# A change to a kernel

A Trainium2 kernel in raw Bass. Each change is traced through the code before it is run; then its result is given, and at the end why.

## The inputs

From the reference program:

~~~python
D_MODEL = 1024
BATCH = 1
SEQ = 512
DEPTH = 2
DEC_BATCH = 8
DEC_SEQ = 1
PAST_LEN = 1024
PAGE_SIZE = 128
HEAD_DIM = 64
ROT_DIM = HEAD_DIM // 4
ROPE_THETA = 500000.0
NSA_HEADS = 8
NSA_GROUPS = 2
NSA_HPG = NSA_HEADS // NSA_GROUPS
CMP_STRIDE = 16
CMP_BLOCK = 2 * CMP_STRIDE
SEL_BLOCK = 64
TOP_N = 16
WINDOW = 512
SB_HEADS = 4
FOX_HEADS = 4
FORGET_BIAS_INIT = 3.0
Q_BLOCK = 128
NSA_W = NSA_HEADS * HEAD_DIM
NSA_KV_W = NSA_GROUPS * HEAD_DIM
SB_W = SB_HEADS * HEAD_DIM
FOX_W = FOX_HEADS * HEAD_DIM
N_IN = NSA_W + 6 * NSA_KV_W + 3 * NSA_HEADS + 3 * SB_W + 3 * FOX_W + FOX_HEADS + 3 * D_MODEL
D_FF = ((8 * D_MODEL + 3 * 256 - 1) // (3 * 256)) * 256
SEL_FORCE_SCORE = 1.0e4
NEG_INF = -1.0e30
RMS_EPS = 1e-6
kernel_name = 'nsa_stickbreak_fox_hybrid_step'
~~~

The reference program's inputs, by name, type and shape:

~~~text
x_prompt: float32 [1, 512, 1024]
x_sample: float32 [8, 1, 1024]
cache_nsa_cmp_kv: float32 [2, 80, 128, 2, 2, 64]
cache_nsa_sel_kv: float32 [2, 80, 128, 2, 2, 64]
cache_sb_kv: float32 [2, 80, 128, 2, 4, 64]
cache_fox_kv: float32 [2, 80, 128, 2, 4, 64]
cache_fox_logf: float32 [2, 80, 128, 4]
state_nsa_win_kv: float32 [2, 8, 512, 2, 2, 64]
page_table: int32 [8, 8]
norm_mix_g: float32 [2, 1024]
norm_ffn_g: float32 [2, 1024]
norm_final_g: float32 [1024]
w_in: float32 [2, 1024, 5916]
b_forget: float32 [2, 4]
cmp_pos: float32 [2, 32, 64]
w_cmp_k: float32 [2, 2048, 64]
w_cmp_v: float32 [2, 2048, 64]
w_up_nsa: float32 [2, 512, 1024]
w_up_sb: float32 [2, 256, 1024]
w_up_fox: float32 [2, 256, 1024]
w_out: float32 [2, 1024, 1024]
w_ffn_gate: float32 [2, 1024, 2816]
w_ffn_up: float32 [2, 1024, 2816]
w_ffn_down: float32 [2, 2816, 1024]
~~~

## The kernel

This version passes the check below. Parts that the changes do not touch are left out, as marked.

~~~python
import concourse.bass as bass
from concourse import mybir
from contextlib import ExitStack
import numpy as np
P = 128
D = 1024
KD = D // P
SEQ, NS = 512, 8
T = SEQ + NS
H2 = T // 2
TT = SEQ // P
DEPTH = 2
PAST, PAGE = 1024, 128
NPG = PAST // PAGE
# ... lines 15 to 34 left out
NATV = (SELV, WINV, SBV, SBV + 1, FXV, FXV + 1)
# ... lines 36 to 57 left out
USLOTS = 6
NKU = UNITS.index(("selv", 0, 0))
KSTEPS = {"cmp": 2, "selk": 2, "wink": 1, "fxk": 2, "sbk": 2}
UT = (4, 5, 6, 7, 12, 13, 14, 15)
# ... lines 62 to 68 stand in the diff
STEPS = ([(("selk", b, 0), ("selk", b + 4, 0), j) for b in range(4) for j in range(2)]
         + [(("wink", b, 0), ("wink", b + 4, 0), 0) for b in range(4)]
         + [(("fxk", b, h), ("sbk", b, h), j) for b in range(NS) for h in range(2) for j in range(2)])
# ... lines 72 to 132 left out
def u_dmas(u):
    return {"cmp": 4, "selk": 8, "selv": 8, "wink": 1, "winv": 1}.get(u[0], 4)
# ... lines 135 to 141 stand in the diff
             kc_own=2, ck_ev=1, cvt_ps=1, cvt_ev=1,
             kt_ps=ksteps, kt_ev=ksteps, kt_ea=CMPT, cs_ps=16, cs_ev=8, cvs_ps=2, cvs_ev=2,
# ... lines 144 to 147 left out
             sc_ps=1, sc_nm=1, sc_exp=1, sc_p=1, pg_ps=1, drop=1, snew=3, s_ev=4, s_nm=3, s_exp=3, s_p=3,
             zt_ps=1, z_abs=1, z_sp=1, zc_ps=1, z_w=1, z_sum=1, dg=3,
# ... lines 150 to 156 stand in the diff
    ALU, ACT, AX = mybir.AluOpType, mybir.ActivationFunctionType, mybir.AxisListType
    PER = layer_counts()
    ctx = ExitStack()
    with ctx:
        def sb(name, shape, dt=f32):
            return ctx.enter_context(nc.sbuf_tensor(name, shape, dt))
        xT = sb("xT", [P, KD, T])
        hT = sb("hT", [P, KD, T])
        PT = sb("PT", [P, NT, T])
        ring = sb("ring", [P, RING, 4096])
        ARENA = 6500
        arena = sb("arena", [P, ARENA])
        units = sb("units", [P, USLOTS, 1024])
        vnat = sb("vnat", [P, len(NATV), TT, P])
# ... lines 171 to 191 left out
        posT = sb("posT", [P, DEPTH, STRIDE])
# ... lines 193 to 197 left out
        pc = sb("pc", [64, 64])
        pgb = sb("pgb", [64, 72])
# ... lines 200 to 205 stand in the diff
        ps = ctx.enter_context(nc.psum_tensor("ps", [P, 8, 512], f32))
        def ar(at, *shape):
            n = int(np.prod(shape))
            v = arena[:, at:at + n]
            if len(shape) == 1:
                return v
            names = "abcd"[:len(shape)]
            return v.rearrange(f"p ({' '.join(names)}) -> p {' '.join(names)}", **dict(zip(names, shape)))
        posn = ar(5120, DEPTH, P)[0:STRIDE]
        sq, rs, rinv = ar(0, 2, T), ar(2 * T, T), ar(3 * T, T)
# ... lines 216 to 223 left out
        SS, PTs, SW, PTw = ar(0, 1025), ar(1028, NPG, 64), ar(1544, 513), ar(2060, 4, 64)
        SF, PTf = ar(2320, 1025), ar(3348, NPG, 32)
        za, zsp, zw = ar(3604, 256), ar(3860, 256), ar(4116, NPG, 32)
        acc = ar(0, 256)
        ZS = arena[64:96, 0:1024]
        LFP = ar(4880, 512)[0:NS * NPG]
        KT = [ar(5396, 2, 512), ar(2320, 2, 512)]
        dg = ar(4372, 3, 64)[0:64]
# ... lines 232 to 246 stand in the diff
            return hT[:, 4 * (l // 2):4 * (l // 2) + 4, l % 2 * H2:(l % 2 + 1) * H2]
        def merged(l):
            first = UT[4 * (l // 2)]
            return PT[:, first:first + 4, l % 2 * H2:(l % 2 + 1) * H2]
# ... lines 251 to 256 stand in the diff
        def C(name, rows=P):
            a, n = CONST[name]
# ... lines 259 to 265 left out
        sems = {}
# ... lines 267 to 286 left out
        def at(eng, name, l, n):
            assert n >= 1, name
            return count(eng, l, PER[name], n + CREDIT.get(name, 0) + BASE.get(name, 0))
# ... lines 290 to 329 left out
        def half(ap):
            return ap.rearrange("p (h t) -> p h t", h=2)
        def pair(b):
            return ps[:, b:b + 2, 0:H2]
        block = ctx.enter_context(nc.Block())
        @block.sync
        def _(sp):
            dma = sp.dma_start
            dma(cst[:, :], A["consts"][:, 0:NKEEP]).then_inc(sems["const_in"], 16)
            dma(hT[:, :, :].rearrange("p a b -> p (a b)")[:, 0:NCONST - NKEEP], A["consts"][:, NKEEP:NCONST]).then_inc(sems["const_in"], 16)
            dma(ar(0, TT, D), A["x_prompt"][0].rearrange("(t p) d -> p t d", p=P)).then_inc(sems["const_in"], 16)
            dma(ar(TT * D, D)[0:NS], A["x_sample"].rearrange("b s d -> (b s) d")).then_inc(sems["const_in"], 16)
            with nc.allow_non_contiguous_dma(reason="norm gains and biases: a few kilobytes, once"):
# ... lines 343 to 345 left out
                dma(gam[:, 2 * DEPTH, :], A["norm_final_g"].rearrange("(k p) -> p k", p=P)).then_inc(sems["const_in"], 16)
# ... lines 347 to 398 left out
            def load_unit(l, n):
# ... lines 400 to 402 left out
                slot, sem = units[:, n % USLOTS, :], sems[f"u{n % USLOTS}"]
# ... lines 404 to 418 left out
                def free():
                    sp.wait_ge(sems[src[0]], at(sp, src[0], Layer(0 if m >= 0 else -1), src[1]))
                if kind == "fxk" and h == 1:
                    first = page(b * NPG)
# ... lines 423 to 432 left out
                else:
# ... lines 434 to 439 left out
                    first = page(b * NPG + h * k)
# ... lines 441 to 462 left out
            sp.wait_ge(sems["win_dma"], 16 * DEPTH)
        @block.tensor
        def _(pe):
            mm = nc.tensor.matmul
            def tp(o, i, n):
                return nc.tensor.transpose(o, i, ident[0:n, 0:n])
# ... lines 469 to 471 left out
            for k in range(KD):
                if k >= 2:
                    pe.wait_ge(sems["x_upd"], k - 1)
                for t in range(TT):
                    tp(ps[:, 2 * (k % 2), t * P:(t + 1) * P], ar(0, TT, D)[:, t, k * P:(k + 1) * P], P)
                tp(ps[:, 2 * (k % 2) + 1, 0:NS], ar(TT * D, D)[0:NS, k * P:(k + 1) * P], NS).then_inc(sems["xt_ps"], 1)
# ... lines 478 to 480 left out
            def norm(l, w):
                pe.wait_ge(sems["x_upd"], count(pe, l, PER["x_upd"], w * KD + KD - 2))
                for k in range(KD):
                    pe.wait_ge(sems["sq_ready"], at(pe, "sq_ready", l, w * KD + k + 1))
                    mm(ps[:, 0, 0:H2], C("ones")[:, 0:P], sq[:, k % 2, 0:H2], start=k == 0, stop=k == KD - 1)
                    mm(ps[:, 1, 0:H2], C("ones")[:, 0:P], sq[:, k % 2, H2:T], start=k == 0, stop=k == KD - 1).then_inc(sems["sq_used"], 1)
# ... lines 487 to 493 left out
            def project(l):
                def post(i):
                    pe.wait_ge(sems["proj_ev"], at(pe, "proj_ev", l, i + 1))
                    if i in ROPE:
# ... lines 498 to 503 left out
                        mm(ps[:, 5, 0:H2], rot, PT[:, i, H2:T], start=True, stop=True).then_inc(sems["rot_ps"], 1)
                def nat(i):
# ... lines 506 to 512 left out
                    for t in range(TT):
                        last = tp(ps[:, 6 + n % 2, t * P:(t + 1) * P], PT[:, i, t * P:(t + 1) * P], P)
                    last.then_inc(sems["nat_ps"], 1)
                for i in range(NT):
                    c = i // 4 if i < 8 else 2 if i < 10 else 3 + (i - 10) // 4
                    w = weights_in(pe, l, ("in", c)).rearrange("p (k n) -> p k n", k=KD)
# ... lines 519 to 529 stand in the diff
                        for t in range(TT):
                            for k in range(KD):
                                mm(ps[:, 5, 264 + 28 * t:292 + 28 * t], hT[:, k, t * P:(t + 1) * P], w[:, k, 256:284], start=k == 0, stop=k == KD - 1)
                        for k in range(KD):
                            last = mm(ps[0:NS, 4, 264:292], hT[:, k, SEQ:T], w[:, k, 256:284], start=k == 0, stop=k == KD - 1)
# ... lines 535 to 552 left out
            def compress(l):
# ... lines 554 to 585 left out
                for q in range(4):
# ... lines 587 to 593 left out
                    if q == 0:
                        pe.wait_ge(sems["ck_ev"], at(pe, "ck_ev", l, 1))
                        tp(ps[0:NCP, 1, 0:P], ckP[:, 1, 0:NCP], P).then_inc(sems["cvt_ps"], 1)
# ... lines 597 to 750 left out
            def score_s(l, i):
# ... lines 752 to 756 left out
                lo, hi = slice(0, 32), slice(32, 64)
                if kind == "fxk":
                    bank, first, qa, qb = 6 + h, b == 0 and j == 0, qf[:, j, b, :], qs[:, j, b, :]
                else:
                    bank, first, qa, qb = 6 + j, b == 0, qn[:, b, lo], qn[:, b + 4, hi]
# ... lines 762 to 848 left out
            def seven(l, g, w1, w2, ws, base, x, t, free):
                def product(bank, w, a, first=False):
                    for k in range(KD // 2):
                        last = mm(ps[:, bank, 0:H2], w[:, k, :], a[:, k, :], start=first and k == 0, stop=True, skip_group_check=True)
                    return last
                def ready(name, n):
                    pe.wait_ge(sems[name], at(pe, name, l, n))
                lo, hi = slice(0, P), slice(P, 2 * P)
                for q in range(2):
                    free("a", q)
                    product(3 * q, w1[q][:, :, lo], x(0), True).then_inc(sems["f_1"], 1)
                for q in range(2):
                    free("b", q)
                    product(3 * q + 1, w2[q][:, :, lo], x(2), True).then_inc(sems["f_11"], 1)
                for q in range(2):
                    ready("t_sum", base + 1)
                    ready("w_sum", 4 * (g + q) + 1)
                    free("d", q)
                    product(3 * q + 2, ws[q][0], t[0], True)
                for q in range(2):
                    ready("t_sum", base + 2)
                    ready("w_sum", 4 * (g + q) + 3)
                    ready("c_1", g + q + 1)
                    product(3 * q, ws[q][1], t[1]).then_inc(sems["f_u"], 1)
                for q in range(2):
                    ready("t_sum", base + 3)
                    ready("c_u", g + q + 1)
                    product(3 * q, ws[q][2], t[2]).then_inc(sems["f_22"], 1)
                for q in range(2):
                    ready("t_sum", base + 4)
                    ready("c_3", g + q + 1)
                    product(3 * q, w2[q][:, :, hi], t[3]).then_inc(sems["f_21"], 1)
                for q in range(2):
                    ready("w_sum", 4 * (g + q) + 4)
                    ready("d_22", g + q + 1)
                    product(3 * q + 2, ws[q][3], x(3)).then_inc(sems["f_12"], 1)
            def merge(l):
# ... lines 886 to 893 left out
                for hf in range(2):
# ... lines 895 to 905 left out
                    for br in range(3):
                        w1, w2 = halves(weights_in(pe, l, ("mg", hf, br)), KD)
                        i = 3 * hf + br
                        def free(bank, q):
# ... lines 910 to 920 left out
                for hf in range(2):
                    w1, w2 = halves(weights_in(pe, l, ("out", hf)), KD)
                    def free(bank, q):
                        if hf:
                            pe.wait_ge(sems["x_upd"], at(pe, "x_upd", l, (1 if bank == "a" else 3) + q))
# ... lines 926 to 928 left out
                        elif bank == "b":
                            wait("u_ready", 8)
                            wait("d_11", 2 * NMG - 1 + q)
                        else:
                            wait("d_12", 2 * NMG - 1 + q)
                    seven(l, 2 * (NMG + hf), w1, w2, [[MS[q][0], MS[q][1], w1[q][:, :, P:2 * P], MS[q][2]] for q in range(2)], 4, merged, OT_, free)
            def ffn(l):
                lo, hi = slice(0, P), slice(P, 2 * P)
# ... lines 937 to 958 stand in the diff
                        if m >= 1:
                            pe.wait_ge(sems[name], at(pe, name, l, m))
                    w1, w2 = (weights_in(pe, l, ("down", n, h))[:, 0:NK * 256].rearrange("p (k n) -> p k n", k=NK) if not h else
                              ring[:, CHUNKS.index(("down", n, h)) % RING, 0:NK * 256].rearrange("p (k n) -> p k n", k=NK) for h in range(2))
                    got("r_7", n)
                    if n == 0:
                        pe.wait_ge(sems["hid"], at(pe, "hid", l, 4 * (NK // 2 + 1)))
                    long(a, w1[:, :, lo], hidden(0)).then_inc(sems["p_1"], 1)
                    weights_in(pe, l, ("down", n, 1))
                    got("r_2", n)
# ... lines 969 to 992 stand in the diff
                project(l)
                compress(l)
                attend(l)
                merge(l)
                norm(l, 1)
# ... lines 998 to 1004 stand in the diff
                    tp(ps[:, 4 + 2 * (k % 2), t * P:(t + 1) * P], hT[:, k, t * P:(t + 1) * P], P)
                tp(ps[0:NS, 5 + 2 * (k % 2), 0:P], hT[:, k, SEQ:T], P).then_inc(sems["y_ps"], 1)
        @block.scalar
        def _(act):
            fn = nc.scalar.activation
# ... lines 1010 to 1015 stand in the diff
                    if k >= 2:
# ... lines 1017 to 1023 stand in the diff
                         SBK: ("sb", 0), SBK + 1: ("sb", P), SBV: ("sb", 256), SBV + 1: ("sb", 256 + P),
                         FXK: ("fox", 0), FXK + 1: ("fox", P), FXV: ("fox", 256), FXV + 1: ("fox", 256 + P)}
                def store(n):
                    t = NAT[n]
                    act.wait_ge(sems["nat_ev"], at(act, "nat_ev", l, n + 1))
                    src = vnat[:, NATV.index(t), :, :] if t in NATV else rows(knat[:, NATK.index(t), :])
# ... lines 1030 to 1038 left out
                def gates():
                    act.wait_ge(sems["gate_ev"], at(act, "gate_ev", l, 1))
                    fn(gnat[:, :, 0:24], gnat[:, :, 0:24], ACT.Sigmoid)
                    fn(gsmp[:, 0:24], gsmp[:, 0:24], ACT.Sigmoid).then_inc(sems["gate_sig"], 1)
                    fn(lft[:, :, :], lfn[:, :, :], ACT.Abs)
                    fn(lfst[:, :], lfs[:, :], ACT.Abs).then_inc(sems["lf_abs"], 1)
# ... lines 1045 to 1048 left out
                    fn(lfst[:, :], lfst[:, :], ACT.Ln, bias=1.0).then_inc(sems["lf_ln"], 1)
                stored = 0
                for i in range(NT):
                    act.wait_ge(sems["proj_ps"], at(act, "proj_ps", l, i + 1))
                    fn(half(PT[:, i, :]), pair(2 * (i % 2)), ACT.Copy, scale=SCALE if i in QTILES else 1.0).then_inc(sems["proj_ev"], 1)
# ... lines 1054 to 1094 left out
            def link(ins):
                acts[0] += 1
                ins.then_inc(sems["act_chain"], 1)
                act.wait_ge(sems["act_chain"], count(act, layer[0], ACT_CHAIN, acts[0]))
# ... lines 1099 to 1107 left out
            def turn(l, n, hh):
# ... lines 1109 to 1114 left out
                if SOFT[u][1] == "cmp":
                    fn(PTb[0:NCP, 0, 0, i * P:(i + 1) * P], ps[0:NCP, 2, 0:P], ACT.Copy).then_inc(sems["pt_ev_a"], 1)
# ... lines 1117 to 1119 left out
            def values(l, u):
                idx, br = SOFT[u]
                if br in ("win", "fox"):
                    act.wait_ge(sems["pv_done"], at(act, "pv_done", l, 2 * u + 2))
                    fn(PT[:, idx if idx < 4 else FXQ + idx - 4, 0:SEQ], ps[:, 3, :], ACT.Copy).then_inc(sems["o_ev"], 1)
            zp = ps[:, 0:3, :].rearrange("p b c -> p (b c)")[:, 0:1280]
            def stick(l, hd):
# ... lines 1127 to 1133 left out
                fn(zt, zt, ACT.Ln, bias=1.0).then_inc(sems["sb_ln"], 1)
            def behind(l, hd):
# ... lines 1136 to 1138 left out
                fn(wb, zp, ACT.Exp).then_inc(sems["sb_w"], 1)
# ... lines 1140 to 1151 left out
            def zs(l, part):
# ... lines 1153 to 1157 left out
                elif part == 3:
                    act.wait_ge(sems["z_sum"], at(act, "z_sum", l, 1))
                    fn(zw[:, :, :].rearrange("p j c -> p (j c)"), za, ACT.Exp).then_inc(sems["z_w"], 1)
# ... lines 1161 to 1164 left out
            def merge(l):
                for hf in range(2):
                    for m in range(12):
# ... lines 1168 to 1170 left out
                        fn(half(UP[:, m, :]), pair(2 * ((m + 3 * hf) % 4)), ACT.Copy).then_inc(sems["mt_ev"], 1)
                    for br in range(3):
                        i = 3 * hf + br
                        def copies(name, made, f, t):
                            for q in range(2):
# ... lines 1176 to 1178 left out
                                fn(MG[:, q, f, t * H2:(t + 1) * H2], ps[:, 3 * q, 0:H2], ACT.Copy).then_inc(sems[made], 1)
                        def sigmoid(name, f, t):
                            for q in range(2):
                                to = MG[:, q, f, t * H2:(t + 1) * H2]
                                act.wait_ge(sems[name], at(act, name, l, 2 * i + q + 1))
                                fn(to, ps[:, 3 * q, 0:H2] if name == "f_21" else to, ACT.Sigmoid).then_inc(sems["sig"], 1)
# ... lines 1185 to 1191 left out
            def ffn(l):
                def copies(name, j, made, m):
                    for q in range(2):
                        act.wait_ge(sems[name], at(act, name, l, (0 if name in ("d_11", "d_12") else 2 * NOUT) + 2 * (NMG + j) + q + 1))
                        fn(FT[:, (m, (4, 5, None, 6)[m])[q]], ps[:, 3 * q, 0:H2], ACT.Copy).then_inc(sems[made], 1)
                def silu(name, j, m):
                    act.wait_ge(sems[name], at(act, name, l, (0 if name in ("d_11", "d_12") else 2 * NOUT) + 2 * (NMG + j) + 1))
                    fn(FT[:, m], ps[:, 0, 0:H2] if name == "f_21" else FT[:, m], ACT.Silu).then_inc(sems["silu"], 1)
                for j in range(NF // 2):
                    if j:
                        act.wait_ge(sems["hid"], at(act, "hid", l, 4 * j))
# ... lines 1203 to 1221 left out
            act.wait_ge(sems["y_ev"], KD)
            act.dma_start(out["y_prompt"][0].rearrange("(t p) d -> p t d", p=P), PT[:, 0:8, :].rearrange("p a b -> p (a b)")[:, 0:4096]
                          .rearrange("p (t d) -> p t d", t=TT)).then_inc(sems["y_dma"], 16)
            act.dma_start(out["y_sample"].rearrange("b s d -> (b s) d"), PT[0:NS, 8:10, :].rearrange("p a b -> p (a b)")[:, 0:D]).then_inc(sems["y_dma"], 16)
            act.wait_ge(sems["y_dma"], 32)
            act.wait_ge(sems["out_dma"], DEPTH * PER["out_dma"])
        @block.gpsimd
        def _(pool):
            with pool.Fori(0, DEPTH) as i0:
# ... lines 1231 to 1246 left out
                lo, hi = slice(0, P), slice(P, 2 * P)
                for i, ch in enumerate([("mg", hf, br) for hf in range(2) for br in range(3)] + [("out", hf) for hf in range(2)]):
                    w = weights_in(pool, l, ch).rearrange("p (k q n) -> p k q n", k=KD, q=2)
                    for q in range(2):
                        g = 2 * i + q
                        a11, a12, a21, a22 = (w[:, 0:4, q, lo], w[:, 4:8, q, lo], w[:, 0:4, q, hi], w[:, 4:8, q, hi])
                        s1, s2, s4 = MS[q]
# ... lines 1254 to 1258 left out
                        tt(s1, a21, a22, ALU.add).then_inc(sems["w_sum"], 1)
                        pool.wait_ge(sems["w_sum"], at(pool, "w_sum", l, 4 * g + 1))
                        apart(pool)
                        tt(a21, a11, a21, ALU.subtract).then_inc(sems["w_sum"], 1)
                        tt(s2, s1, a11, ALU.subtract).then_inc(sems["w_sum"], 1)
                        pool.wait_ge(sems["w_sum"], at(pool, "w_sum", l, 4 * g + 3))
                        apart(pool)
                        if i:
                            pool.wait_ge(sems["f_12"], at(pool, "f_12", l, g - 1))
                            apart(pool)
                        tt(s4, a12, s2, ALU.subtract).then_inc(sems["w_sum"], 1)
                pool.wait_ge(sems["f_12"], at(pool, "f_12", l, 2 * (NMG + NOUT)))
                apart(pool)
                for j in range(NF // 2):
                    w = weights_in(pool, l, ("ffn", j)).rearrange("p (q k n) -> p q k n", q=2, k=KD)
# ... lines 1274 to 1282 stand in the diff
                        pool.wait_ge(sems["w_sum"], at(pool, "w_sum", l, 8 * (NMG + NOUT) + 4 * g + 1))
                        apart(pool)
                        tt(s2, s1, a11, ALU.subtract).then_inc(sems["w_sum"], 1)
                        pool.wait_ge(sems["w_sum"], at(pool, "w_sum", l, 8 * (NMG + NOUT) + 4 * g + 3))
                        apart(pool)
                        tt(s4, a12, s2, ALU.subtract).then_inc(sems["w_sum"], 1)
                for n in range(4):
                    w1, w2 = (weights_in(pool, l, ("down", n, h))[:, 0:NK * 256].rearrange("p (k n) -> p k n", k=NK) for h in range(2))
                    a11, a12, a21, a22 = w1[:, :, lo], w2[:, :, lo], w1[:, :, hi], w2[:, :, hi]
                    if n == 0:
                        pool.wait_ge(sems["f_12"], at(pool, "f_12", l, NG))
                    else:
                        pool.wait_ge(sems["p_7"], at(pool, "p_7", l, n))
                    apart(pool)
                    tt(DS[0], a21, a22, ALU.add).then_inc(sems["dw_sum"], 1)
                    tt(DS[1], a11, a21, ALU.subtract).then_inc(sems["dw_sum"], 1)
                    pool.wait_ge(sems["dw_sum"], at(pool, "dw_sum", l, 4 * n + 1))
                    apart(pool)
                    tt(DS[2], DS[0], a11, ALU.subtract).then_inc(sems["dw_sum"], 1)
                    pool.wait_ge(sems["dw_sum"], at(pool, "dw_sum", l, 4 * n + 3))
                    apart(pool)
                    tt(DS[3], a12, DS[2], ALU.subtract).then_inc(sems["dw_sum"], 1)
        @block.vector
        def _(dve):
            v = nc.vector
            chain, layer = [0], [0]
            def link(ins):
                chain[0] += 1
                ins.then_inc(sems["dve_chain"], 1)
                dve.wait_ge(sems["dve_chain"], count(dve, layer[0], DVE_CHAIN, chain[0]))
            def own(ins, name, l, n):
                ins.then_inc(sems[name], 1)
                dve.wait_ge(sems[name], at(dve, name, l, n))
# ... lines 1316 to 1318 left out
            last = v.tensor_copy(maskb[:, P:4 * P], hT[:, :, :].rearrange("p a b -> p (a b)")[:, 0:3 * P])
# ... lines 1320 to 1324 left out
            for k in range(KD):
                dve.wait_ge(sems["xt_ps"], k + 1)
                v.tensor_copy(xT[:, k, 0:SEQ], ps[:, 2 * (k % 2), :])
                v.tensor_copy(xT[:, k, SEQ:T], ps[:, 2 * (k % 2) + 1, 0:NS]).then_inc(sems["x_upd"], 1)
# ... lines 1329 to 1339 stand in the diff
                    dve.wait_ge(sems["proj_ev"], at(dve, "proj_ev", l, i + 1))
                    dve.wait_ge(sems["rot_ps"], at(dve, "rot_ps", l, r + 1))
                    v.tensor_tensor(half(ropet), pair(4), half(C("sin")), ALU.mult)
                    link(v.tensor_tensor(PT[:, i, :], PT[:, i, :], C("cos"), ALU.mult))
                    v.tensor_tensor(PT[:, i, :], PT[:, i, :], ropet, ALU.add).then_inc(sems["rope_done"], 1)
                def nat(i):
                    n = NAT.index(i)
                    dve.wait_ge(sems["nat_ps"], at(dve, "nat_ps", l, n + 1))
                    dst = vnat[:, NATV.index(i), :, :].rearrange("p t c -> p (t c)") if i in NATV else knat[:, NATK.index(i), :]
# ... lines 1349 to 1372 left out
                v.scalar_tensor_tensor(lfs[:, :], lfs[:, :], 0.0, lfst[:, :], ALU.min, ALU.subtract).then_inc(sems["lf_done"], 1)
# ... lines 1374 to 1384 left out
                v.tensor_scalar(ncum[:, :], ps[0:4, 4, :], -1.0, None, ALU.mult).then_inc(sems["cum_ev"], 1)
# ... lines 1386 to 1425 left out
            def weigh(l, n):
# ... lines 1427 to 1435 left out
                v.reciprocal(rr[:, b, :], sm[:, b, :]).then_inc(sems["rr_ready"], 1)
# ... lines 1437 to 1455 left out
            def sc(l, part):
                if part == 0:
                    dve.wait_ge(sems["sc_ps"], at(dve, "sc_ps", l, 1))
                    v.tensor_reduce(s1[:, 0:1], ps[0:64, 5, 64:64 + NCS], AX.X, ALU.max, negate=True).then_inc(sems["sc_nm"], 1)
                elif part == 1:
# ... lines 1461 to 1463 left out
                    v.tensor_scalar(pc[:, 0:NCS], pc[:, 0:NCS], s1[:, 2:3], None, ALU.mult).then_inc(sems["sc_p"], 1)
# ... lines 1465 to 1501 left out
            def soft(l, i):
# ... lines 1503 to 1514 left out
                v.tensor_reduce(s1[0:rows, c:c + 1], S[0:rows], AX.X, ALU.max, negate=True).then_inc(sems["s_nm"], 1)
            def weigh_s(l, i):
# ... lines 1517 to 1523 left out
                v.tensor_scalar(dg[0:rows, i, 0:rows], ident[0:rows, 0:rows], S[0:rows, n:n + 1], None, ALU.mult).then_inc(sems["dg"], 1)
# ... lines 1525 to 1534 left out
            def value_s(l, b, h):
# ... lines 1536 to 1539 left out
                for rows, c0, w, new in ((slice(0, 64), P * (b // 4), P, b % 4 == 0), (slice(64, 128), 0, 256, b == 0)):
                    o, mine, to = ps[rows, 4 + 3 * (b % 2), 0:w], C("mine")[rows, b:b + 1], acc[rows, c0:c0 + w]
# ... lines 1542 to 1546 left out
            def attend(l):
# ... lines 1548 to 1552 left out
                for g in range(G):
                    r = slice(g * DH, (g + 1) * DH)
                    for t in range(4):
                        v.tensor_copy(PT[r, t, SEQ:T], ps[r, 6, g * 4 + t:g * 4 + t + 57:8])
                    for f in range(2):
                        v.tensor_copy(PT[r, FXQ + f, SEQ:T], ps[r, 6, 64 + f * 16 + g:64 + f * 16 + g + 15:2])
                        last = v.tensor_copy(PT[r, SBQ + f, SEQ:T], ps[r, 6, 96 + f * 16 + g:96 + f * 16 + g + 15:2])
# ... lines 1560 to 1565 stand in the diff
            def merge(l):
                sums(l, 0, quarter, MT)
                a, b, d = ([ps[:, 3 * q + i, 0:H2] for q in range(2)] for i in range(3))
                for hf in range(2):
                    for br in range(3):
                        i = 3 * hf + br
                        def add(name, copied, bank, f, t, made):
                            for q in range(2):
                                to = MG[:, q, f, t * H2:(t + 1) * H2]
                                dve.wait_ge(sems[name], at(dve, name, l, 2 * i + q + 1))
                                dve.wait_ge(sems[copied], at(dve, copied, l, 2 * i + q + 1))
                                v.tensor_tensor(to, to, bank[q], ALU.add).then_inc(sems[made], 1)
                        def mult(f):
                            for q in range(2):
# ... lines 1580 to 1583 left out
                                if br == 0:
                                    dve.wait_ge(sems["mt_ev"], at(dve, "mt_ev", l, 12 * hf + c + 1))
                                    v.tensor_tensor(u, sg, up, ALU.mult).then_inc(sems["mul"], 1)
# ... lines 1587 to 1600 left out
                for hf in range(2):
                    g = 2 * (NMG + hf)
                    def add(name, t, h, bank, to, n=None):
                        for q in range(2):
# ... lines 1605 to 1610 left out
                            if to:
                                last.then_inc(sems[to], 1)
                    add("f_1", 0, 0, a, "c_1")
                    add("f_11", 0, 0, b, None, "c_1")
                    add("f_u", 0, 1, a, "c_u")
                    add("f_22", 1, 1, a, "c_3")
# ... lines 1617 to 1625 stand in the diff
                    def mult(m, other, name):
                        i = (0, 3, 2, 1).index(m)
                        dve.wait_ge(sems["silu"], at(dve, "silu", l, 4 * j + i + 1))
                        dve.wait_ge(sems[name], at(dve, name, l, {"d_11": 2 * NMG, "d_12": 2 * NMG}.get(name, 2 * (NMG + NOUT)) + 2 * j + 2))
                        v.tensor_tensor(PT[:, 2 * j + m // 2, m % 2 * H2:(m % 2 + 1) * H2], FT[:, m], other, ALU.mult).then_inc(sems["hid"], 1)
                    for q in range(2):
                        dve.wait_ge(sems["f_11"], at(dve, "f_11", l, 2 * (NMG + NOUT + j) + q + 1))
                        dve.wait_ge(sems["c_1"], at(dve, "c_1", l, 2 * (NMG + NOUT + j) + q + 1))
                        v.tensor_tensor(c11[q], c11[q], b[q], ALU.add).then_inc(sems["d_11"], 1)
                    for q in range(2):
                        dve.wait_ge(sems["c_3"], at(dve, "c_3", l, 2 * (NMG + NOUT + j) + q + 1))
                        v.tensor_tensor(c22[q], c22[q], d[q], ALU.add).then_inc(sems["d_22"], 1)
                    mult(0, c11[1], "d_11")
                    mult(3, c22[1], "d_22")
                    mult(2, a[1], "f_21")
                    for q in range(2):
                        dve.wait_ge(sems["f_12"], at(dve, "f_12", l, 2 * (NMG + NOUT + j) + q + 1))
                        v.tensor_tensor(c12[q], c12[q], d[q], ALU.add).then_inc(sems["d_12"], 1)
                    mult(1, c12[1], "d_12")
# ... lines 1645 to 1656 stand in the diff
                    def add(x, bank):
                        return v.tensor_tensor(x, x, bank, ALU.add)
                    dve.wait_ge(sems["p_1"], at(dve, "p_1", l, n + 1))
                    own(add(x11, a), "r_1", l, n + 1)
                    dve.wait_ge(sems["p_2"], at(dve, "p_2", l, n + 1))
                    add(x11, b).then_inc(sems["r_2"], 1)
                    dve.wait_ge(sems["p_6"], at(dve, "p_6", l, n + 1))
                    own(add(x12, a), "r_u", l, n + 1)
                    dve.wait_ge(sems["p_3"], at(dve, "p_3", l, n + 1))
                    own(add(x12, e), "r_3", l, n + 1)
                    add(x12, d).then_inc(sems["x_upd"], 1)
                    dve.wait_ge(sems["p_7"], at(dve, "p_7", l, n + 1))
                    add(x22, a)
                    own(add(x21, a), "r_7", l, n + 1)
                    add(x22, d).then_inc(sems["r_d"], 1)
                    dve.wait_ge(sems["p_4"], at(dve, "p_4", l, n + 1))
                    add(x21, f).then_inc(sems["x_upd"], 1)
            with dve.Fori(0, DEPTH) as i:
                l = layer[0] = in_layers(dve, i)
                v.tensor_copy(gl[:, :, :], gam[:, bass.ds(2 * i, 2), :])
                v.tensor_copy(posL[:, :], posT[:, bass.ds(i, 1), :].rearrange("p a c -> p (a c)"))
                link(v.tensor_copy(bfl[:, :], bfb[:, bass.ds(i, 1), :].rearrange("p a c -> p (a c)")))
                norm(l, 0, lambda k: gl[:, 0, k:k + 1])
                project(l)
# ... lines 1681 to 1687 stand in the diff
            chain[0] = 0
            norm(DEPTH, 0, lambda k: gam[:, 2 * DEPTH, k:k + 1])
            yp = PT[:, 0:8, :].rearrange("p a b -> p (a b)")[:, 0:4096].rearrange("p (t d) -> p t d", t=TT)
            ysm = PT[0:NS, 8:10, :].rearrange("p a b -> p (a b)")[:, 0:D]
            for k in range(KD):
                dve.wait_ge(sems["y_ps"], k + 1)
                v.tensor_copy(yp[:, :, k * P:(k + 1) * P], ps[:, 4 + 2 * (k % 2), :].rearrange("p (t c) -> p t c", t=TT))
                v.tensor_copy(ysm[:, k * P:(k + 1) * P], ps[0:NS, 5 + 2 * (k % 2), 0:P]).then_inc(sems["y_ev"], 1)
def constants():
    t = np.zeros((P, NCONST), np.float32)
    def put(name, a):
        c, n = CONST[name]
        t[0:a.shape[0], c:c + n] = a.reshape(a.shape[0], n)
# ... lines 1701 to 1756 left out
~~~

## The check

Each version is built for the chip and then run in the instruction-level simulator with its race detector on. The run must end, and the outputs must be finite and agree with the reference within bounds. A version can fail by a data race, a semaphore race, a deadlock, NaN or inf, wrong values, a read of memory that it has not written, or a refusal by the build. The simulator fills memory that was never written with NaN and refuses most reads of bytes that still belong to an earlier tile.

## Change 1, to the kernel above

~~~diff
--- before.py
+++ after.py
@@ -62,7 +62,7 @@
 OUT_DONE = (1, 3, 0, 2, 5, 7, 4, 6)
 NMG, NOUT = 6, 2
 NG = 2 * (NMG + NOUT) + NF
-ACT_CHAIN, DVE_CHAIN = 12, 86
+ACT_CHAIN, DVE_CHAIN = 12, 88
 PAIRS = [("nsa", t) for t in range(4)] + [("fox", 0), ("fox", 1)]
 SOFT = [(p, br) for p in range(4) for br in ("cmp", "sel", "win")] + [(4, "fox"), (5, "fox")]
 ITEMS = [(u, i) for u in range(len(SOFT)) for i in range(TT)]
@@ -135,7 +135,7 @@
 def layer_counts():
     items = len(ITEMS)
     ksteps = CMPT + len(TURNS)
-    c = dict(sq_ready=2 * KD, sq_used=2 * KD, rs_ready=2, h_ready=2 * KD, x_upd=2 * KD,
+    c = dict(sq_ready=2 * KD, sq_used=2 * KD, rs_ready=4, h_ready=4 * KD, x_upd=2 * KD,
              proj_ps=NT, proj_ev=NT, rot_ps=len(ROPE), rope_done=len(ROPE), nat_ps=len(NAT), nat_ev=len(NAT),
              new_ps=1, new_ev=1, gate_ps=1, gate_ev=1, gate_sig=1, lf_abs=1, lf_ln=1, lf_done=1, cum_ps=1, cum_ev=1,
              sig_dma=32, lf_in=16 * NS * NPG, out_dma=16 * (len(NAT) + len(STORED) + 2), q_ev=1, new_ready=1,
@@ -150,7 +150,7 @@
              v_sel=2 * NS, v_fox=2 * NS, v_sb=2 * NS, acc_up=NS, so_ps=1, so_ev=1,
              mt_ps=24, mt_ev=24, sig=48, mul=24, u_ready=8, t_sum=12, w_sum=4 * NG,
              f_1=NG, f_11=NG, f_u=NG, f_22=NG, f_21=NG, f_12=NG, c_1=NG, c_u=NG, c_3=NG, d_11=NG - 4, d_22=NG, d_12=NG - 4, silu=2 * NF, hid=2 * NF,
-             t_down=9, dw_sum=16, p_1=4, p_2=4, p_6=4, p_3=4, p_7=4, p_4=4, r_1=4, r_2=4, r_u=4, r_3=4, r_7=4, r_d=4)
+             t1_down=6, t23_down=12, t4_down=1, dw_sum=16, p_1=4, p_2=4, p_6=4, p_3=4, p_7=4, p_4=4, r_1=4, r_2=4, r_u=4, r_3=4, r_7=4, r_d=4)
     return c
 def build(nc, A, out):
     f32, bf16, i32 = mybir.dt.float32, mybir.dt.bfloat16, mybir.dt.int32
@@ -200,6 +200,7 @@
         s1 = sb("s1", [64, 32])
         pgt = sb("pgt", [1, NS * NPG], i32)
         epsb = sb("epsb", [P, 1])
+        root = sb("root", [P, 1])
         gl = sb("gl", [P, 2, KD])
         posL = sb("posL", [P, STRIDE])
         bfl = sb("bfl", [P, 4])
@@ -232,15 +233,17 @@
         DM, pcT, t17 = ar(4564, 160)[0:NS], ar(4724, 64)[0:64], ar(4788, 4, 20)[0:64]
         UP = ar(0, 12, T)
         FT = ar(0, 7, H2)
-        BT = ar(2080, 4, KD // 2, H2)
         WS = [units[:, :, :].rearrange("p a b -> p (a b)")[:, 2048 * i:2048 * (i + 1)].rearrange("p (s k n) -> p s k n", s=4, k=KD // 2)
-              for i in range(3)]
+              for i in range(2)]
         allunits, allvnat = (units[:, :, :].rearrange("p a b -> p (a b)"), vnat[:, :, :, :].rearrange("p a b c -> p (a b c)"))
         MG = allvnat[:, 0:8 * H2].rearrange("p (q f t) -> p q f t", q=2, f=2)
         NK = NF // 2
-        DT = [v.rearrange("p (k t) -> p k t", k=NK) for v in
-              (vnat[:, :, :, :].rearrange("p a b c -> p (a b c)")[:, 0:NK * H2], hT[:, :, :].rearrange("p a b -> p (a b)")[:, 0:NK * H2], ar(2080, NK * H2))]
-        DS = [units[:, :, :].rearrange("p a b -> p (a b)")[:, 1408 * i:1408 * (i + 1)].rearrange("p (k n) -> p k n", k=NK) for i in range(4)]
+        def by_k(v):
+            return v.rearrange("p (k t) -> p k t", t=H2)
+        U0, V0, H0 = units[:, :, :].rearrange("p a b -> p (a b)"), vnat[:, :, :, :].rearrange("p a b c -> p (a b c)"), hT[:, :, :].rearrange("p a b -> p (a b)")
+        D1, D4 = by_k(V0[:, 0:NK * H2]), by_k(ar(2080, NK * H2))
+        D2 = [by_k(U0[:, 4096:4096 + 7 * H2])[:, k] for k in range(7)] + [by_k(ar(5200, 4 * H2))[:, k] for k in range(4)]
+        DS = [space[:, 1408 * i:1408 * (i + 1)].rearrange("p (k n) -> p k n", k=NK) for space in (U0, H0) for i in range(2)]
         def hidden(l):
             return PT[:, NK * (l // 2):NK * (l // 2) + NK, l % 2 * H2:(l % 2 + 1) * H2]
         def quarter(l):
@@ -251,6 +254,7 @@
         def three(space, in_place):
             t = [space[:, 4 * H2 * i:4 * H2 * (i + 1)].rearrange("p (k t) -> p k t", k=4) for i in range(3)]
             return [t[0], t[1], in_place, t[2]]
+        BT = three(arena[:, 2080:2080 + 12 * H2], quarter(1))
         MT, OT_ = three(allunits, quarter(1)), three(hT[:, :, :].rearrange("p a b -> p (a b)"), merged(1))
         MS = [[(allunits[:, 3120 + 512 * i:3632 + 512 * i] if i < 5 else allvnat[:, 8 * H2:8 * H2 + 512]).rearrange("p (k n) -> p k n", k=4)
                for i in range(3 * q, 3 * q + 3)] for q in range(2)]
@@ -519,11 +523,13 @@
                     j = i - (0, 4, 8, 10, 14, 18)[c]
                     if i >= 2:
                         pe.wait_ge(sems["proj_ev"], at(pe, "proj_ev", l, i - 1))
-                    for k in range(KD):
-                        if i == 0:
-                            pe.wait_ge(sems["h_ready"], at(pe, "h_ready", l, k + 1))
+                    for k in range(KD if i else 0):
                         mm(ps[:, 2 * (i % 2), 0:H2], w[:, k, j * P:(j + 1) * P], hT[:, k, 0:H2], start=k == 0, stop=k == KD - 1)
                         last = mm(ps[:, 2 * (i % 2) + 1, 0:H2], w[:, k, j * P:(j + 1) * P], hT[:, k, H2:T], start=k == 0, stop=k == KD - 1)
+                    for t in range(2 if i == 0 else 0):
+                        for k in range(KD):
+                            pe.wait_ge(sems["h_ready"], at(pe, "h_ready", l, t * KD + k + 1))
+                            last = mm(ps[:, t, 0:H2], w[:, k, 0:P], hT[:, k, t * H2:(t + 1) * H2], start=k == 0, stop=k == KD - 1)
                     last.then_inc(sems["proj_ps"], 1)
                     if i == WINV:
                         pe.wait_ge(sems["rope_done"], at(pe, "rope_done", l, ROPE.index(WINK)))
@@ -937,22 +943,24 @@
                 for j in range(NF // 2):
                     w = weights_in(pe, l, ("ffn", j)).rearrange("p (q k n) -> p q k n", q=2, k=KD)
                     w1, w2 = [w[:, q, 0:KD // 2] for q in range(2)], [w[:, q, KD // 2:KD] for q in range(2)]
-                    ws = [[WS[(2 * j + q) % 3][:, i] for i in (0, 2, 1, 3)] for q in range(2)]
+                    ws = [[WS[(2 * j + q) % 2][:, i] for i in (0, 2, 1, 3)] for q in range(2)]
                     def free(bank, q):
                         if j == 0:
+                            if bank == "b":
+                                pe.wait_ge(sems["rs_ready"], at(pe, "rs_ready", l, 4))
                             if bank != "d":
-                                pe.wait_ge(sems["h_ready"], at(pe, "h_ready", l, KD + (KD // 2 if bank == "a" else KD)))
+                                pe.wait_ge(sems["h_ready"], at(pe, "h_ready", l, 2 * KD + (KD // 2 if bank == "a" else KD)))
                         elif bank == "a":
                             name, n = (("silu", 4 * (j - 1) + 3), ("hid", 4 * (j - 1) + 3))[q]
                             pe.wait_ge(sems[name], at(pe, name, l, n))
                         else:
                             name = {"b": "d_11", "d": "d_12"}[bank]
                             pe.wait_ge(sems[name], at(pe, name, l, 2 * (NMG + j - 1) + q + 1))
-                    seven(l, 2 * (NMG + NOUT + j), w1, w2, ws, 8, quarter, [BT[:, i] for i in range(4)], free)
+                    seven(l, 2 * (NMG + NOUT + j), w1, w2, ws, 8, quarter, BT, free)
                 a, b, d, e, f = 6, 7, 2, 3, 4
                 def long(bank, w, x, first=True):
                     for k in range(NK):
-                        last = mm(ps[:, bank, 0:H2], w[:, k, :], x[:, k, :], start=first and k == 0, stop=True, skip_group_check=True)
+                        last = mm(ps[:, bank, 0:H2], w[:, k, :], x[k] if x is D2 else x[:, k, :], start=first and k == 0, stop=True, skip_group_check=True)
                     return last
                 for n in range(4):
                     def got(name, m):
@@ -969,24 +977,24 @@
                     if n == 0:
                         pe.wait_ge(sems["hid"], at(pe, "hid", l, 2 * NF))
                     long(b, w2[:, :, lo], hidden(2)).then_inc(sems["p_2"], 1)
-                    got("t_down", 6)
+                    got("t1_down", 6)
                     got("dw_sum", 4 * n + 1)
                     got("r_d", n)
-                    long(d, DS[0], DT[0])
-                    got("t_down", 7)
+                    long(d, DS[0], D1)
+                    got("t23_down", 11)
                     got("dw_sum", 4 * n + 3)
                     got("r_1", n + 1)
-                    long(a, DS[2], DT[1], False).then_inc(sems["p_6"], 1)
+                    long(a, DS[2], D2, False).then_inc(sems["p_6"], 1)
                     got("dw_sum", 4 * n + 4)
                     got("r_3", n)
                     long(e, DS[3], hidden(3)).then_inc(sems["p_3"], 1)
-                    got("t_down", 8)
+                    got("t23_down", 12)
                     got("r_u", n + 1)
                     long(a, DS[1], hidden(1), False).then_inc(sems["p_7"], 1)
-                    got("t_down", 9)
+                    got("t4_down", 1)
                     if n:
                         pe.wait_ge(sems["x_upd"], at(pe, "x_upd", l, KD + 2 * n))
-                    long(f, w2[:, :, hi], DT[2]).then_inc(sems["p_4"], 1)
+                    long(f, w2[:, :, hi], D4).then_inc(sems["p_4"], 1)
             with pe.Fori(0, DEPTH) as i:
                 l = in_layers(pe, i)
                 norm(l, 0)
@@ -998,7 +1006,7 @@
                 ffn(l)
             norm(DEPTH, 0)
             for k in range(KD):
-                pe.wait_ge(sems["h_ready"], at(pe, "h_ready", DEPTH, k + 1))
+                pe.wait_ge(sems["h_ready"], at(pe, "h_ready", DEPTH, KD + k + 1))
                 if k >= 2:
                     pe.wait_ge(sems["y_ev"], k - 1)
                 for t in range(TT):
@@ -1010,6 +1018,7 @@
             act.wait_ge(sems["const_ok"], 1)
             act.wait_ge(sems["init_z"], 2)
             def norm(l, w):
+                fn(root[:, :], epsb[:, :], ACT.Sqrt)
                 for k in range(KD):
                     act.wait_ge(sems["x_upd"], at(act, "x_upd", l, k + 1)) if w else act.wait_ge(sems["x_upd"], count(act, l, PER["x_upd"], k + 1))
                     tile = OUT_DONE[k] if w else k
@@ -1017,7 +1026,8 @@
                         act.wait_ge(sems["sq_used"], at(act, "sq_used", l, w * KD + k - 1))
                     fn(sq[:, k % 2, :], xT[:, tile, :], ACT.Square).then_inc(sems["sq_ready"], 1)
                 act.wait_ge(sems["sq_used"], at(act, "sq_used", l, (w + 1) * KD))
-                fn(half(rs), pair(0), ACT.Sqrt, bias=epsb[:, 0:1], scale=1.0 / D).then_inc(sems["rs_ready"], 1)
+                for t in range(2):
+                    fn(rs[:, t * H2:(t + 1) * H2], ps[:, t, 0:H2], ACT.Sqrt, bias=epsb[:, 0:1], scale=1.0 / D).then_inc(sems["rs_ready"], 1)
             def project(l):
                 rows = lambda a: a.rearrange("p (t c) -> p t c", t=TT)
                 names = {CMPK: ("cmp", 0), CMPV: ("cmp", P), SELK: ("sel", 0), SELV: ("sel", P), WINK: ("win", 0), WINV: ("win", P),
@@ -1274,9 +1284,9 @@
                     for q in range(2):
                         g = 2 * j + q
                         a11, a12, a21, a22 = (w[:, q, 0:4, lo], w[:, q, 4:8, lo], w[:, q, 0:4, hi], w[:, q, 4:8, hi])
-                        s1, s3, s2, s4 = (WS[g % 3][:, i] for i in range(4))
-                        if g >= 3:
-                            pool.wait_ge(sems["f_12"], at(pool, "f_12", l, 2 * (NMG + NOUT) + g - 2))
+                        s1, s3, s2, s4 = (WS[g % 2][:, i] for i in range(4))
+                        if g >= 2:
+                            pool.wait_ge(sems["f_12"], at(pool, "f_12", l, 2 * (NMG + NOUT) + g - 1))
                         apart(pool)
                         tt(s1, a21, a22, ALU.add).then_inc(sems["w_sum"], 1)
                         tt(s3, a11, a21, ALU.subtract).then_inc(sems["w_sum"], 1)
@@ -1329,11 +1339,15 @@
             dve.wait_ge(sems["post_ps"], 1)
             v.tensor_copy(posT[:, :, :], ps[:, 4, 0:DEPTH * STRIDE].rearrange("p (l c) -> p l c", l=DEPTH)).then_inc(sems["init_z"], 1)
             dve.wait_ge(sems["init_z"], 2)
-            def norm(l, w, g):
-                dve.wait_ge(sems["rs_ready"], at(dve, "rs_ready", l, w + 1))
-                link(v.reciprocal(rinv, rs))
-                for k in range(KD):
-                    v.scalar_tensor_tensor(hT[:, k, :], xT[:, k, :], g(k), rinv, ALU.mult, ALU.mult).then_inc(sems["h_ready"], 1)
+            def norm(l, w, g, amid=lambda: None):
+                for t in range(2):
+                    dve.wait_ge(sems["rs_ready"], at(dve, "rs_ready", l, 2 * w + t + 1))
+                    link(v.reciprocal(ps[:, 6 + t, 0:H2], rs[:, t * H2:(t + 1) * H2]))
+                    for k in range(KD):
+                        to = slice(t * H2, (t + 1) * H2)
+                        v.scalar_tensor_tensor(hT[:, k, to], xT[:, k, to], g(k), ps[:, 6 + t, 0:H2], ALU.mult, ALU.mult).then_inc(sems["h_ready"], 1)
+                        if t and k == KD // 2 - 1:
+                            amid()
             def project(l):
                 def rope(i):
                     r = ROPE.index(i)
@@ -1560,6 +1574,8 @@
                 last.then_inc(sems["so_ev"], 1)
             def sums(l, base, x, t):
                 own(v.tensor_tensor(t[0], x(1), x(0), ALU.subtract), "t_sum", l, base + 1)
+                later_sums(l, base, x, t)
+            def later_sums(l, base, x, t):
                 v.tensor_tensor(t[1], x(3), t[0], ALU.subtract).then_inc(sems["t_sum"], 1)
                 own(v.tensor_tensor(t[2], x(3), x(1), ALU.subtract), "t_sum", l, base + 3)
                 v.tensor_tensor(t[3], x(2), t[1], ALU.subtract).then_inc(sems["t_sum"], 1)
@@ -1617,9 +1633,13 @@
                     add(None, 1, 1, d, "d_22", "c_3")
                     add("f_21", 1, 0, a, "x_upd")
                     add("f_12", 0, 1, d, "x_upd", "c_u")
+            def first_sum(l):
+                dve.wait_ge(sems["h_ready"], at(dve, "h_ready", l, 3 * KD + KD // 2))
+                v.tensor_tensor(BT[0], quarter(1), quarter(0), ALU.subtract).then_inc(sems["t_sum"], 1)
             def ffn(l):
-                dve.wait_ge(sems["h_ready"], at(dve, "h_ready", l, 2 * KD))
-                sums(l, 8, quarter, [BT[:, i] for i in range(4)])
+                dve.wait_ge(sems["h_ready"], at(dve, "h_ready", l, 4 * KD))
+                dve.wait_ge(sems["t_sum"], at(dve, "t_sum", l, 9))
+                later_sums(l, 8, quarter, BT)
                 for j in range(NF // 2):
                     a, b, d = ([ps[:, 3 * q + i, 0:H2] for q in range(2)] for i in range(3))
                     c11, c12, c22 = ((FT[:, i], FT[:, i2]) for i, i2 in ((0, 4), (1, 5), (3, 6)))
@@ -1645,12 +1665,20 @@
                     if j <= NK // 2:
                         dve.wait_ge(sems["hid"], at(dve, "hid", l, 4 * (j + 1)))
                         k = slice(2 * j, min(2 * j + 2, NK))
-                        v.tensor_tensor(DT[0][:, k], hidden(1)[:, k], hidden(0)[:, k], ALU.subtract).then_inc(sems["t_down"], 1)
+                        v.tensor_tensor(D1[:, k], hidden(1)[:, k], hidden(0)[:, k], ALU.subtract).then_inc(sems["t1_down"], 1)
+                    if j >= NK // 2:
+                        k = slice(max(2 * j - NK, 0), 2 * j - NK + 2)
+                        n = k.stop - k.start
+                        d2 = units[:, :, :].rearrange("p a b -> p (a b)")[:, 4096 + k.start * H2:] if k.start < 7 else ar(5200 + (k.start - 7) * H2, n * H2)
+                        done = 2 * (j - NK // 2)
+                        dve.wait_ge(sems["hid"], at(dve, "hid", l, 4 * (j + 1)))
+                        dve.wait_ge(sems["t1_down"], at(dve, "t1_down", l, 6))
+                        own(v.tensor_tensor(by_k(d2[:, 0:n * H2]), hidden(3)[:, k], D1[:, k], ALU.subtract), "t23_down", l, done + 1)
+                        v.tensor_tensor(hidden(1)[:, k], hidden(3)[:, k], hidden(1)[:, k], ALU.subtract).then_inc(sems["t23_down"], 1)
                 dve.wait_ge(sems["hid"], at(dve, "hid", l, 2 * NF))
-                dve.wait_ge(sems["t_down"], at(dve, "t_down", l, 6))
-                v.tensor_tensor(DT[1], hidden(3), DT[0], ALU.subtract).then_inc(sems["t_down"], 1)
-                own(v.tensor_tensor(hidden(1), hidden(3), hidden(1), ALU.subtract), "t_down", l, 8)
-                v.tensor_tensor(DT[2], hidden(2), DT[1], ALU.subtract).then_inc(sems["t_down"], 1)
+                dve.wait_ge(sems["t23_down"], at(dve, "t23_down", l, 12))
+                v.tensor_tensor(D4[:, 0:7], hidden(2)[:, 0:7], by_k(U0[:, 4096:4096 + 7 * H2]), ALU.subtract)
+                v.tensor_tensor(D4[:, 7:11], hidden(2)[:, 7:11], by_k(ar(5200, 4 * H2)), ALU.subtract).then_inc(sems["t4_down"], 1)
                 a, b, d, e, f = (ps[:, i, 0:H2] for i in (6, 7, 2, 3, 4))
                 for n in range(4):
                     x11, x12, x21, x22 = (xT[:, 2 * n + c, t * H2:(t + 1) * H2] for c in range(2) for t in range(2))
@@ -1681,7 +1709,7 @@
                 compress(l)
                 attend(l)
                 merge(l)
-                norm(l, 1, lambda k: gl[:, 1, k:k + 1])
+                norm(l, 1, lambda k: gl[:, 1, k:k + 1], lambda: first_sum(l))
                 ffn(l)
             assert chain[0] == DVE_CHAIN, chain
             layer[0] = DEPTH
~~~

### Trace

1. Hunks in order:
   - `DVE_CHAIN` goes from 86 to 88.
   - `rs_ready` goes to 4 and `h_ready` to 4*KD.
   - `t_down` is split into `t1_down=6`, `t23_down=12`, `t4_down=1`.
   - `root` [P,1] is added.
   - `WS` has 2 slots; `D1`, `D2`, `D4` replace `DT`; `DS` is split over units and hT; `BT` becomes `three(arena[...])`.
   - PE `project`: tile 0 runs by half, banks 0 and 1.
   - PE `ffn`: new waits in `free`, `ws` mod 2, `long` indexes `D2`.
   - PE final transposes wait for `KD + k + 1`.
   - ACT `norm`: a dummy Sqrt into `root`, then the Sqrt by halves.
   - Pool: `WS[g % 2]`, wait `g - 1`.
   - DVE `norm`: by halves, the reciprocal goes to PSUM banks 6 and 7, with an `amid` callback.
   - DVE `sums` is split; `first_sum` is added.
   - DVE `ffn`: `D2` and hidden(1) are made inside the j loop, `D4` after it.
   - The second norm passes `first_sum`.

2. Counts. Each DVE norm now links twice. Two norms per layer give 86 + 2 = 88, which matches. `rs_ready` is 2 per norm, 4 per layer. `h_ready` is 16 per norm, 32 per layer. D_FF = 2816, so NF = 22, NK = 11 and NG = 16 + 22 = 38. `t1_down` is incremented for j = 0..5, six times. `t23_down` is incremented twice for each of j = 5..10, twelve times. All agree.

3. Is each `D2` piece written in the right place? At j=5, k = slice(max(-1,0), 1) = 0:1, at units 4096. At j=6, k = 1:3; at j=8, k = 5:7; at j=9, k = 7:9 at arena 5200; at j=10, k = 9:11 at 5720, ending at 6240 of 6500. The units part ends at 4096 + 1820 = 5916 of 6144. hidden(3)[:, k] is PT tile 11 + k. At j=10 that is tiles 20 and 21, covered by `hid` 4*(j+1) = 44. The in-place write of hidden(1) follows `t1_down` 6, so D1 has already used the old values. These close.

4. Do the spaces overlap live data? WS now ends at 4096, so D2 starts just behind it. BT covers 2080 to 2080 + 3120 = 5200, so D2's arena part starts just behind that. D4 (2080 to 4940) lands on BT only after `hid` 44, whose last mult followed `f_12`; the PE has finished with BT. D1 takes 2860 of vnat's 3072. DS[2] and DS[3] take hT 0:2816. At n=0 Pool waits for `f_12` at NG, so every product reading hT and WS is complete; later it waits for `p_7`, behind the reads of DS[2] in `p_6` and DS[3] in `p_3`. The next norm's hT writes need `rs_ready`, hence `sq_used`, hence PE work after those products; the Trainium skill's TensorE page has matmuls start and complete in program order. The loads of next-layer units are in omitted lines and are not judged.

5. Pool with two WS slots: g=2 waits for `f_12` at base + 1, the product of g=0. g=21 waits for base + 20, which is g=19, the previous owner of slot 1. No cycle: `f_12` of pair j needs only the sums of pair j. Closed.

6. `project` tile 0: for t=0, k=0 the PE waits for `h_ready` 1. The DVE reached it through `rs_ready` 1, so ACT has finished reading bank 0. For t=1 it waits for 9, behind `rs_ready` 2, so bank 1 is free. The last wait is 16, so every normalisation read of banks 6 and 7 is over before `nat` can write `ps[:, 6 + n % 2, ...]`.

7. Second norm and ffn. `free("a", q)` waits for 2*KD + 4 = 20, which covers quarter(0), and bank 0 was read by then. `free("b", q)` waits for `rs_ready` 4 before bank 1 and `h_ready` 24 for quarter(2). `first_sum` runs after t=1, k=3: 16 + 8 + 4 = 28 = 3*KD + KD//2, exactly its wait. It is the ninth `t_sum`; `later_sums` gives 10 to 12. The products use banks 3q, 3q+1, 3q+2, at most 5, so banks 6 and 7 stay the DVE's. `long(a, ...)` on bank 6 comes after `hid`, later than the DVE's norm reads. ACT's copy of `f_1` into `FT[:, 4]` (1040:1300) overwrites rs half 0, whose reciprocal preceded `h_ready` 20. Closed.

8. Operands: the reciprocal writes fp32 into PSUM, and `scalar_tensor_tensor` has one SBUF tensor and one PSUM tensor. The Trainium skill's PSUM page allows VectorE 4-byte writes and at most one PSUM tensor input. `root` is written by ACT from `epsb`; the writer of `epsb` is in omitted lines.

9. Final norm, `norm(DEPTH, 0, ...)`. Is every PE write to banks 6 and 7 behind the DVE's last read of the reciprocal there? The DVE's t=1 pass does
   `v.scalar_tensor_tensor(hT[:, k, to], xT[:, k, to], g(k), ps[:, 6 + t, 0:H2], ...)`
   so it reads bank 7, columns 0:260, for k = 0..7, raising `h_ready` from 9 to 16 relative to the layer base.
   The PE loop waits `at(pe, "h_ready", DEPTH, KD + k + 1)`:
   - k=0: waits for 9, writes banks 4 and 5. No overlap.
   - k=1: waits for 10, and `if k >= 2` skips `y_ev`. It writes bank 6 through `ps[:, 4 + 2 * (k % 2), ...]` and then `tp(ps[0:NS, 5 + 2 * (k % 2), 0:P], ...)`, which is bank 7, partitions 0:8, columns 0:128.

   Count 10 means only that the DVE has finished k=1 of half 1. Its reads of bank 7 for k = 2..7 are still to come.

10. Does another edge hold the PE back? Bank 6 is safe: half 0 ended at count 8. For bank 7 the only printed waits ahead of k=1's transposes are `h_ready` 9 and 10. `y_ev` first appears at k=2 and the DVE raises it only after its whole norm, too late to protect k=1. Nothing orders the k=1 write against the DVE reads at k=2..7. They share bank, quadrant and bytes. The PSUM page also says TensorE writing and VectorE reading one bank and quadrant at once is a collision. Previously the reciprocal was `rinv` in SBUF, so this overlap did not exist. It follows from the printed order on every schedule.

11. Weighing: layer-loop accesses, counts and spaces close where printed. The unordered pair in the final norm is certain: the PE's sample transpose of k=1 into bank 7 against DVE reads of the reciprocal. Overwritten columns could also give wrong rows 0 to 7 in half 1, but the race detector should report the unordered accesses first. The forecast is a data race on PSUM bank 7 in the epilogue.

Verdict before the run: it fails with a data race (chance of passing: 4 in 100).

### Result

The version failed with a data race.

~~~text
PsumBankConflict: PSUM bank conflict (core 0): PE WRITE(ps) and the earlier DVE READ(ps) both use PSUM bank 7, partitions 0-31, and nothing orders them: the earlier instruction is DVE instruction #1753 and engine PE is only synchronized with DVE instructions through #1747.
Prior Instruction I-22538 : DVE TensorScalarPtr out=[dt.float32@hT_set+3900:[[4160, 128], [1, 260]]] in=[dt.float32@xT_set+3900:[[4160, 128], [1, 260]], dt.float32@gam_set+39:[[40, 128], [1, 1]], dt.float32@ps_set+3584:[[4096, 128], [1, 260]]] op0=AluOpType.mult reverse0=False op1=AluOpType.mult reverse1=False apply_transpose=False is_tensor_scalar_addr=False is_scalar_tensor_tensor=True is_tensor_tensor_scan=False negate_second_output=False  update:S[h_ready]++1
Current Instruction I-14819 :  PE Matmult out=[dt.float32@ps_set+3584:[[4096, 8], [1, 128]]] in=[dt.float32@cst_set:[[3446, 128], [1, 128]], dt.float32@hT_set+1032:[[4160, 128], [1, 8]]] start_tensor_calc=True stop_tensor_calc=True is_transpose=True tile_size=(128, 32) tile_position=(0, 0)  update:S[y_ps]++1
~~~

## Trying a fix

Steps 9 and 10 found this. PE's write at `ps` 3584 with `hT` 1032 is the k=1 sample transpose; #1747 is half 1's k=1, `h_ready` 10. DVE #1753, `hT` 3900, is k=7. From k=1 the transposes need count 16; k=0 keeps its early start.

~~~diff
--- before.py
+++ after.py
@@ -1007,5 +1007,5 @@
             norm(DEPTH, 0)
             for k in range(KD):
-                pe.wait_ge(sems["h_ready"], at(pe, "h_ready", DEPTH, KD + k + 1))
+                pe.wait_ge(sems["h_ready"], at(pe, "h_ready", DEPTH, 2 * KD if k else KD + 1))
                 if k >= 2:
                     pe.wait_ge(sems["y_ev"], k - 1)
~~~

Count 16 arrives only after the DVE's last read of bank 7, so k=1 can no longer meet it, and k=0 stays in banks 4 and 5. The DVE raises all sixteen without waiting for `y_ps`, so no cycle forms and no total changes. Later transposes are already held by `y_ev`. The remaining risk is wrong values hidden behind the race, since the outputs were not yet compared; the printed sums look consistent. Chance of passing: 88 in 100.

The patched version passed the check.

The pass confirms that the wait for count 16 removes the conflict, that no deadlock follows, and that the outputs agree with the reference; the patched version was not run on a chip. The patch cures the fault. It orders slightly more than it must: k=1's four prompt transposes into bank 6 also wait for count 16, though only the sample transpose into bank 7 needs it. The halved norm and k=0's early start stay.

## Why change 1 failed

The rule is on the Trainium skill's PSUM page: accesses of two engines to one bank and quadrant must be ordered. Before the change the reciprocal lay in SBUF as `rinv`, so a wait for each k of `hT` was enough; nothing in banks 6 and 7 was still to be read.

A run on a chip could go wrong too: the page reports `PSUM_COLLISION` and wrong reads when the two accesses coincide, and columns 0:128 of the reciprocal on partitions 0-7 can be overwritten while still needed.

The trace in hindsight. The forecast before the run was right. Step 9 decided it, and step 10 closed the remaining protection, since `y_ev` first acts at k=2; both hold. The result confirms the bank, the quadrant and the engine pair. The patched version shares the lines of the Pool, WS and D2 checks in steps 3 to 5 and passes. Step 4 left next-layer unit loads and step 8 the writer of `epsb` to omitted lines; neither bears on this failure.

To carry over. When a temporary moves from SBUF into a PSUM bank, list every access of another engine to that bank and quadrant, the epilogue included. Check that each is ordered against all accesses to the temporary, not only against the producer's current k step, and that a later write over its bytes comes after its last read.
